# A change to a kernel

A Trainium2 kernel in raw Bass for eight cores. Each change is traced through the code before it is run; then its result is given, and at the end why.

## The inputs

From the reference program:

~~~python
D_MODEL = 1024
BATCH = 4
SEQ = 8192
DEPTH = 1
Q_BLOCK = 128
EPS = 1e-6
FOX_WIDTH = D_MODEL // 2
FOX_HEAD_DIM = 64
FOX_HEADS = FOX_WIDTH // FOX_HEAD_DIM
S5_WIDTH = D_MODEL // 2
S5_GROUP = 16
S5_GROUPS = S5_WIDTH // S5_GROUP
S5_STATE = 64
DT_MIN = 1e-3
DT_MAX = 1e-1
PROJ_SIZES = (FOX_WIDTH, FOX_WIDTH, FOX_WIDTH, FOX_HEADS, FOX_WIDTH,
              S5_WIDTH, S5_WIDTH,
              D_MODEL, D_MODEL)
PROJ_WIDTH = sum(PROJ_SIZES)
def setup_inputs(seed: int = 0) -> dict:
    key = jax.random.key(seed)
    ks = jax.random.split(key, 24)
    D, L, G, P, Cg = D_MODEL, DEPTH, S5_GROUPS, S5_STATE, S5_GROUP
    f32 = jnp.float32
    def nrm(k, shape, fan_in, s=1.0):
        return s * jax.random.normal(k, shape, f32) * fan_in ** -0.5
    x = jax.random.normal(ks[0], (BATCH, SEQ, D), f32)
    c = jax.random.normal(ks[1], (BATCH, D), f32)
    w_ada = nrm(ks[2], (L, D, 3 * D), D, 0.3)
    b_ada = 0.02 * jax.random.normal(ks[3], (L, 3 * D), f32)
    g_norm = 1.0 + 0.05 * jax.random.normal(ks[4], (L, D), f32)
    w_in = nrm(ks[5], (L, D, PROJ_WIDTH), D)
    b_f = 3.0 + 0.5 * jax.random.normal(ks[6], (L, FOX_HEADS), f32)
    n_idx = jnp.arange(P, dtype=f32)
    a_re = -0.5 + 0.01 * jax.random.normal(ks[7], (L, G, P), f32)
    a_im = jnp.broadcast_to(math.pi * n_idx, (L, G, P)) + 0.01 * jax.random.normal(ks[8], (L, G, P), f32)
    log_dt = jax.random.uniform(ks[9], (L, G), f32, math.log(DT_MIN), math.log(DT_MAX))
    b_re = nrm(ks[10], (L, G, P, Cg), 2 * Cg)
    b_im = nrm(ks[11], (L, G, P, Cg), 2 * Cg)
    c_re = nrm(ks[12], (L, G, Cg, P), 2 * P)
    c_im = nrm(ks[13], (L, G, Cg, P), 2 * P)
    d_skip = jax.random.normal(ks[14], (L, S5_WIDTH), f32)
    w_glu = nrm(ks[15], (L, S5_WIDTH, S5_WIDTH), S5_WIDTH)
    b_glu = 0.02 * jax.random.normal(ks[16], (L, S5_WIDTH), f32)
    w_up_a = nrm(ks[17], (L, FOX_WIDTH, D), FOX_WIDTH)
    w_up_b = nrm(ks[18], (L, S5_WIDTH, D), S5_WIDTH)
    w_out = nrm(ks[19], (L, D, D), D)
    g_final = 1.0 + 0.05 * jax.random.normal(ks[20], (D,), f32)
    return {"x": x, "c": c, "w_ada": w_ada, "b_ada": b_ada, "g_norm": g_norm,
            "w_in": w_in, "b_f": b_f, "a_re": a_re, "a_im": a_im, "log_dt": log_dt,
            "b_re": b_re, "b_im": b_im, "c_re": c_re, "c_im": c_im, "d_skip": d_skip,
            "w_glu": w_glu, "b_glu": b_glu, "w_up_a": w_up_a, "w_up_b": w_up_b,
            "w_out": w_out, "g_final": g_final}
~~~

## The kernel

This version passes the check below. Parts that the changes do not touch are left out, as marked.

~~~python
import math
import numpy as np
import ml_dtypes
from contextlib import ExitStack
import concourse.bass as bass
import concourse.mybir as mybir
from concourse.bass_utils import run_bass_kernel_spmd
F32 = mybir.dt.float32
BF16 = mybir.dt.bfloat16
I32 = mybir.dt.int32
AF = mybir.ActivationFunctionType
ALU = mybir.AluOpType
D = 1024
EPS = 1e-6
NCORES = 8
PI = math.pi
C_Q, C_K, C_V, C_F, C_ZA, C_U, C_ZB, C_GA, C_GB = 0, 512, 1024, 1536, 1544, 2056, 2568, 3080, 4104
PW = 5128
GELU_C = 0.7978845608028654
MAGIC = 12582912.0
NCH = 8
NS = 16
T = 8192
KR = 70
TPI = 6.283
# ... lines 26 to 28 left out
    def __init__(self, sem):
        self.sem = sem
        self.n = 0
    def inc(self, ins):
        ins.then_inc(self.sem, 1)
        self.n += 1
        return self.n
def build(NB=8):
    nc = bass.Bass("TRN2", target_bir_lowering=False)
    K = Ctx()
    K.nc = nc
    def din(name, shape, dt=F32):
        return nc.dram_tensor(name, list(shape), dt, kind="ExternalInput").ap()
    def dscr(name, shape, dt):
        return nc.dram_tensor(name, list(shape), dt, kind="Internal").ap()
    K.x = din("x", [T, D])
    K.cT = din("cT", [128, 8])
    K.w_ada = din("w_ada", [D, 3 * D])
    K.bada_col = din("bada_col", [128, 24])
    K.bgate_rep = din("bgate_rep", [128, D])
    K.gn_col = din("gn_col", [128, 8])
    K.w_in = din("w_in", [D, PW])
    K.bf_rep = din("bf_rep", [128, 32])
    K.w_glu = din("w_glu", [512, 512])
    K.bglu_col = din("bglu_col", [128, 4])
    K.w_up_a = din("w_up_a", [512, D])
    K.w_up_b = din("w_up_b", [512, D])
    K.w_out = din("w_out", [D, D])
    K.gfin_rep = din("gfin_rep", [128, D])
    K.s5_lam = din("s5_lam", [32, 2, 2, 64])
    K.s5_ldt = din("s5_ldt", [128, 32])
    K.s5_b = din("s5_b", [128, 32, 16])
    K.s5_bs = din("s5_bs", [128, 32, 16])
    K.s5_c = din("s5_c", [512, 2, 2, 64])
    K.s5_d = din("s5_d", [128, 32])
    K.ident_b = din("ident_b", [128, 128], BF16)
    K.ident_f = din("ident_f", [128, 128])
    K.perm_in = din("perm_b", [128, 128], BF16)
    K.tri_in = din("tri_f", [128, 128])
    K.msk_in = din("msk_b", [128, 128], BF16)
    K.tmask = din("tmask", [128, 128])
    K.nvec = din("nvec", [128, 512])
    K.ones_in = din("ones_rows", [3, T], BF16)
    K.first_in = din("first", [128, 2])
    K.out = nc.dram_tensor("out", [T // 2, D], F32, kind="ExternalOutput").ap()
    K.hT_d = dscr("hT_d", [NCH, 128, 8, 512], BF16)
    K.K_d = dscr("K_d", [8, KR, T], BF16)
    K.Q_d = dscr("Q_d", [8, KR, T // 2], BF16)
    K.V_d = dscr("V_d", [8, 128, 64, 65], BF16)
    K.yaT_d = dscr("yaT_d", [NCH, 128, 4, 512], BF16)
    K.U_d = dscr("U_d", [32, 16, 16, 512], BF16)
    K.M_d = dscr("M_d", [32, 128, 10, 128], BF16)
    K.tab_d = dscr("tab_d", [32, 128, 2, 512], BF16)
    K.y_d = dscr("y_d", [8, 512, 512], BF16)
    K.wo_d = dscr("wo_d", [128, 8, D], BF16)
    with ExitStack() as es:
        K.sem = lambda name: es.enter_context(nc.semaphore(name))
        def sb(name, shape, dt=F32, stack=es):
            return stack.enter_context(nc.sbuf_tensor(name, list(shape), dt))
        def ps(name, shape, dt=F32, stack=es):
            return stack.enter_context(nc.psum_tensor(name, list(shape), dt))
        K.sb = sb
        K.ps = ps
        K.cst = sb("cst", [128, 4])
        K.id_b = sb("id_b", [128, 128], BF16)
        K.id_f = sb("id_f", [128, 128])
        K.perm = sb("perm", [128, 128], BF16)
        K.tri = sb("tri", [128, 128])
        K.msk = sb("msk", [128, 128], BF16)
        K.ones_f = sb("ones_f", [128, 128])
        K.first = sb("first_s", [128, 2])
        K.modc = sb("modc", [128, 16])
        K.acol = sb("acol", [128, 8])
        K.phi = sb("phi", [128, 32])
        K.mag16 = sb("mag16", [128, 32])
# ... lines 104 to 119 left out
def setup(K):
    nc = K.nc
    pe, act, dve, pool, sp = nc.tensor, nc.scalar, nc.vector, nc.gpsimd, nc.sync
    NE = 24
    with ExitStack() as st:
        def sb(name, shape, dt=F32):
            return K.sb(name, shape, dt, st)
        def ps(name, shape, dt=F32):
            return K.ps(name, shape, dt, st)
# ... lines 129 to 183 left out
        N_ADA = 12
        NPQ = 40
# ... lines 186 to 294 left out
        def pool_prog():
            for dst, c0, w in ((K.wk, C_K, 512), (K.wu, C_U, 512), (K.wv, C_V, 512), (K.wf, C_F, 8), (K.wq, C_Q, 512)):
                pool.dma_start(out=dst[:], in_=K.w_in[:, c0:c0 + w].rearrange("(kc p) n -> p kc n", p=128)).then_inc(K.s_wp, 16)
            for i in range(NPQ):
                pool.wait_ge(s_u, i + 1)
                dst = P23[:, :, i, :] if i < 23 else Q17[:, :, i - 23, :]
                pool.tensor_tensor(out=dst, in0=u1[i % 2][:], in1=u2[i % 2][:], op=ALU.add).then_inc(s_pq, 1)
            for b in range(8):
                if b >= 2:
                    pool.wait_ge(s_m[b % 2], 16 * (b // 2))
                if b == 0:
                    pool.wait_ge(s_pq, NPQ)
                pool.tensor_copy(out=M4[b % 2][:, :, 6:8, :].rearrange("p g m q -> p g (m q)"),
                                 in_=Q17[:, 4 * b:4 * b + 4, 1:17, :].rearrange("p g a c -> p g (a c)")).then_inc(s_ca, 1)
        def dve_prog():
            v = Chain(s_v)
            def step(ins):
                v.inc(ins)
                dve.wait_ge(s_v, v.n)
            def reduce_angle(t, ti, tf, x, shift):
                step(dve.tensor_scalar(out=t, in0=x, scalar1=1.0 / (2 * PI), scalar2=64.5 + shift / (2 * PI), op0=ALU.mult, op1=ALU.add))
                step(dve.tensor_copy(out=ti, in_=t))
                step(dve.tensor_copy(out=tf, in_=ti))
                step(dve.tensor_tensor(out=t, in0=t, in1=tf, op=ALU.subtract))
                step(dve.tensor_scalar(out=t, in0=t, scalar1=0.0, scalar2=None, op0=ALU.is_lt))
                step(dve.tensor_tensor(out=tf, in0=tf, in1=t, op=ALU.subtract))
                step(dve.tensor_scalar(out=tf, in0=tf, scalar1=-2 * PI, scalar2=128 * PI + shift, op0=ALU.mult, op1=ALU.add))
                step(dve.tensor_tensor(out=t, in0=x, in1=tf, op=ALU.add))
                dve.tensor_scalar(out=t, in0=t, scalar1=3.14159, scalar2=-3.14159, op0=ALU.min, op1=ALU.max).then_inc(s_arg, 1)
# ... lines 324 to 414 left out
            for b in range(8):
                if b >= 2:
                    dve.wait_ge(s_m[b % 2], 16 * (b // 2))
                M = M4[b % 2]
# ... lines 419 to 440 left out
        def sb(name, shape, dt=F32):
            return K.sb(name, shape, dt, st)
# ... lines 443 to 473 left out
        def act_prog():
            for b in range(8):
                if b >= 2:
                    act.wait_ge(s_st[b % 2], 16 * (b // 2))
                act.wait_ge(s_arg, 2 * b + 1)
                act.activation(out=tcs[b % 2][:, :, 1, :], in_=rr[b % 2][:], func=AF.Sin, scale=TPI).then_inc(s_fun, 1)
                act.wait_ge(s_arg, 2 * b + 2)
                act.activation(out=tcs[b % 2][:, :, 0, :], in_=ra[b % 2][:], func=AF.Sin, scale=-2 * PI, bias=K.cst[:, 2:3]).then_inc(s_fun, 1)
        def dve_prog():
            v = Chain(s_v)
            def step(ins):
                v.inc(ins)
                dve.wait_ge(s_v, v.n)
# ... lines 487 to 512 left out
def proj(K):
    nc = K.nc
    pe, act, dve, pool, sp = nc.tensor, nc.scalar, nc.vector, nc.gpsimd, nc.sync
    with ExitStack() as st:
        def sb(name, shape, dt=F32):
            return K.sb(name, shape, dt, st)
        def ps(name, shape, dt=F32):
            return K.ps(name, shape, dt, st)
# ... lines 521 to 533 left out
        PS_ = sb("p_pairs", [128, 8, 32])
        EX = sb("p_before", [128, 8, 32])
        G = sb("p_G", [128, 4, 8, 16])
# ... lines 537 to 539 left out
        R = hn[0][:, 0:3, 0:512].rearrange("p r (q n) -> p r q n", q=4)
        RN = hn[1][:, 0:3, 0:512].rearrange("p r (q n) -> p r q n", q=4)
        ptr = [ps(f"p_ptr{i}", [128, 2, 512], BF16) for i in range(2)]
        PF = [ps(f"p_pf{i}", [128, 512]) for i in range(5)]
# ... lines 544 to 548 left out
        s_c = K.sem("p_const")
# ... lines 550 to 556 left out
        s_pf = K.sem("p_pf")
# ... lines 558 to 574 left out
        def n_act(i):
            return i // 2 + 1
        def n_dve(i):
            return (i + 1) // 2
# ... lines 579 to 598 left out
        def pool_prog():
            for i in range(2):
                mm = pool.memset(Vs[i][:, :, :, 64:65], 1.0)
            mm.then_inc(s_one, 1)
            pool.wait_ge(s_one, 1)
            for s in range(NS):
                h_t = hT[s % 2]
                if s % 2 == 1:
                    pool.wait_ge(s_hTa, 2 * (s + 1))
                    pool.wait_ge(s_hTd, 2 * (s + 1))
                    pool.dma_start(out=K.hT_d[s // 2], in_=h_t[:]).then_inc(s_hst[s % 2], 16)
                i = at[("K", s, 3)]
                pool.wait_ge(s_pfa, n_act(i))
                pool.wait_ge(s_pfd, n_dve(i))
                for half in range(2):
                    pool.dma_start(out=K.K_d.rearrange("(f a) r n -> a r f n", a=2)[half, 0:64, :, s * 512:(s + 1) * 512],
                                   in_=Ks[s % 2][half * 64:half * 64 + 64]).then_inc(s_kst[s % 2], 16)
                i = at[("V", s, 3)]
                pool.wait_ge(s_pfa, n_act(i))
                pool.wait_ge(s_pfd, n_dve(i))
                pool.dma_start(out=K.V_d[:, :, s * 4:s * 4 + 4, :].rearrange("h p t e -> p h t e"), in_=Vs[s % 2][:]).then_inc(s_vst[s % 2], 16)
                if s % 2 == 1:
                    b = s // 2
                    i = at[("Q", s, 3)]
                    pool.wait_ge(s_pfa, n_act(i))
                    pool.wait_ge(s_pfd, n_dve(i))
                    for half in range(2):
                        pool.dma_start(out=K.Q_d.rearrange("(f a) r n -> a r f n", a=2)[half, 0:64, :, b * 512:(b + 1) * 512],
                                       in_=Qs[b % 2][half * 64:half * 64 + 64]).then_inc(s_qst[b % 2], 16)
            for i in range(2):
                pool.wait_ge(s_kst[i], 32 * 8)
                pool.wait_ge(s_vst[i], 16 * 8)
                pool.wait_ge(s_qst[i], 32 * 4)
            pool.wait_ge(s_hst[1], 16 * 8)
# ... lines 633 to 695 left out
            def copy(dst, src, scale):
                return act.activation(out=dst, in_=src, func=AF.Copy, scale=scale)
            def norm(s):
                x_t = xt[s % 2]
                act.wait_ge(s_x[s % 2], 16 * (s // 2 + 1))
                for t in range(4):
                    if s + t >= 1:
                        act.wait_ge(s_sq, 5 * s + t)
                    act.activation(out=junk[:], in_=x_t[:, t, :], func=AF.Square, accum_out=ss[s % 2][:, t:t + 1]).then_inc(s_sq, 1)
                act.wait_ge(s_sq, 5 * s + 4)
                if s >= 2:
                    act.wait_ge(s_hn, s - 1)
                act.activation(out=rstd[s % 2][:], in_=ss[s % 2][:], func=AF.Sqrt, scale=1.0 / D, bias=K.cst[:, 0:1]).then_inc(s_sq, 1)
# ... lines 709 to 767 left out
        def dve_prog():
            v = Chain(s_v)
            def step(ins):
                v.inc(ins)
                dve.wait_ge(s_v, v.n)
            def copy(dst, src, scale):
                if isinstance(scale, float) and scale == 1.0:
                    return dve.tensor_copy(out=dst, in_=src)
                return dve.tensor_scalar(out=dst, in0=src, scalar1=scale, scalar2=None, op0=ALU.mult)
            def norm(s):
                dve.wait_ge(s_sq, 5 * s + 5)
                dve.reciprocal(out=rstd[s % 2][:], in_=rstd[s % 2][:]).then_inc(s_rs, 1)
                dve.wait_ge(s_rs, s + 1)
                if s >= 2:
                    dve.wait_ge(s_tr, 4 * (s - 1))
                for t in range(4):
                    mm = dve.tensor_scalar(out=hn[s % 2][:, t, :], in0=xt[s % 2][:, t, :], scalar1=rstd[s % 2][:, t:t + 1], scalar2=None, op0=ALU.mult)
                mm.then_inc(s_hn, 1)
            def turned(s, k):
                n = 4 * s + k
                dve.wait_ge(s_tr, n + 1)
                if k == 1 and s >= 2:
                    i = at[("V", s - 2, 3)] + (4 if s % 2 else 0)
                    dve.wait_ge(s_pf, i + 1)
                    dve.wait_ge(s_f, s - 1)
                    if s % 2 == 1:
# ... lines 794 to 799 left out
            def block(s):
                o, ch = s % 2, s // 2
                for j, key in enumerate(uses[at[("K", s, 0)]:at[("V", s, 3)] + 1 + (4 if o else 0)]):
# ... lines 803 to 805 left out
                    if i % 2 == 1:
                        dve.wait_ge(s_pf, i + 1)
                        if kind == "K":
                            if s >= 2:
# ... lines 810 to 831 left out
            step(dve.memset(EX[:, :, 0:1], 0.0))
            dve.wait_ge(s_c, 16)
            norm(0)
            norm(1)
# ... lines 836 to 847 left out
            def by_pair(tile, q, o):
                return tile[:, q].rearrange("p h (c o t) -> p h c o t", c=2, o=2)[:, :, :, o, :]
            def pairs(tile, q):
                return tile[:, :, q * 8:(q + 1) * 8].rearrange("p h (c t) -> p h c t", c=2)
# ... lines 852 to 881 left out
def attn_tiles():
    tiles = []
    for g in range(NCH):
        for h in range(8):
            for kt in range(8 * g):
                tiles.append((g, h, [(kt, 0, 4, 0, False)]))
            P, O = 8 * g, 8 * g + 4
# ... lines 889 to 894 left out
DVE_OPS = {"h": 2, "T": 1, "t1": 1, "t2": 1, "x": 4, "arg": 4, "yo": 1, "nat": 4, "za": 2, "zb": 3, "ua": 1, "ub": 2, "o": 1, "fin": 5}
def plan():
    W = Ctx()
    tiles = attn_tiles()
    W.tiles = tiles
    W.NSLOT = len(tiles) // 2
    W.first = [next(i for i, t in enumerate(tiles) if t[0] * 8 + t[1] == u) for u in range(64)]
    W.last = [W.first[u + 1] - 1 if u + 1 < 64 else len(tiles) - 1 for u in range(64)]
# ... lines 903 to 925 left out
    due = {}
    W.units, W.bank, W.start, W.end = [], {}, {}, {}
    W.before = {}
    W.mm_at = []
    slot, credit = 4, 0.0
    on_bank = [None] * 8
    n_mm = []
    pending = list(order)
    def rate(s):
        return (0.22 if s < 250 else 0.24) if s <= W.NSLOT else 0.95
    n = 0
    while pending or turned:
        if turned and (slot >= turned[0][0] or not pending):
            keys = turned.pop(0)
            slot = max(slot, keys[0])
            pending = keys[1] + pending
        key = pending.pop(0)
        kind = key[0]
        late = slot > W.NSLOT + 1
        bank = n % 2 if not late else min(range(8), key=lambda i: (due[on_bank[i]] if on_bank[i] else -1, i))
# ... lines 946 to 972 left out
        W.end[key] = e
        W.units.append(key)
        W.bank[key] = bank
# ... lines 976 to 1015 left out
    W.n_mm = n_mm
    dve = [e for _, e in sorted(enumerate(dve), key=lambda t: (t[1][0], t[1][1], t[0]))]
    act = [e for _, e in sorted(enumerate(act), key=lambda t: (t[1][0], t[1][1], t[0]))]
    W.end_slot = max(dve[-1][0], act[-1][0], len(n_mm)) + 1
    W.dve_at = [[k for s, _, k in dve if s == a] for a in range(W.end_slot + 1)]
    W.act_at = [[k for s, _, k in act if s == a] for a in range(W.end_slot + 1)]
    W.d1, W.dn, W.an = {}, {}, {}
    c = 0
    for _, _, key in dve:
        W.d1[key] = c + 1
        c += DVE_OPS[key[0]]
        W.dn[key] = c
    for i, (_, _, key) in enumerate(act):
        W.an[key] = i + 1
    W.pf = {key: i + 1 for i, key in enumerate(W.units)}
    return W
def stage2(K):
    nc = K.nc
    pe, act, dve, pool, sp = nc.tensor, nc.scalar, nc.vector, nc.gpsimd, nc.sync
    W = plan()
    tiles, NSLOT, first, last = W.tiles, W.NSLOT, W.first, W.last
    NKV = 4
    with ExitStack() as st:
        def sb(name, shape, dt=F32):
            return K.sb(name, shape, dt, st)
        def ps(name, shape, dt=F32):
            return K.ps(name, shape, dt, st)
        Kc = [sb(f"a_K{i}", [KR, 1024], BF16) for i in range(NKV)]
        Vc = [sb(f"a_V{i}", [128, 8, 65], BF16) for i in range(NKV)]
        Qb = [sb(f"a_Q{i}", [KR, 512], BF16) for i in range(3)]
        pT = [sb(f"a_pT{i}", [128, 1024], BF16) for i in range(3)]
        rec = [sb(f"a_rec{i}", [128, 4]) for i in range(2)]
# ... lines 1048 to 1053 left out
        wua = sb("z_wua", [128, 4, 1024], BF16)
        wub = sb("z_wub", [128, 4, 1024], BF16)
        wgl = sb("z_wgl", [128, 4, 512], BF16)
        wo = sb("z_wo", [128, 8, 1024], BF16)
        hTb = [sb(f"z_hT{i}", [128, 8, 512], BF16) for i in range(2)]
# ... lines 1059 to 1064 left out
        thb = [sb(f"z_th{i}", [128, 512], BF16) for i in range(4)]
        tmp = [sb(f"z_t{i}", [128, 512]) for i in range(4)]
        xj = [sb(f"z_x{i}", [128, D]) for i in range(4)]
        junk = sb("z_junk", [128, D], BF16)
        gfin = sb("z_gfin", [128, D])
        bgl = sb("z_bgl", [128, 4])
        ss2 = [sb(f"z_ss{i}", [128, 4]) for i in range(2)]
        rstd = [sb(f"z_rstd{i}", [128, 4]) for i in range(2)]
        yo = [sb(f"q_y{i}", [128, 512], BF16) for i in range(2)]
        h1 = hTb[1][:].rearrange("p k n -> p (k n)")
        U = [h1[:, i * 1024:(i + 1) * 1024].rearrange("p (d n) -> p d n", d=2) for i in range(2)]
        tb = [h1[:, 2048 + i * 1024:2048 + (i + 1) * 1024].rearrange("p (c n) -> p c n", c=2) for i in range(2)]
        m1 = merged[:].rearrange("p k n -> p (k n)")
        M = [m1[:, i * 1280:(i + 1) * 1280].rearrange("p (m q) -> p m q", m=10) for i in range(2)]
        X = [m1[:, 2560 + i * 512:2560 + (i + 1) * 512].rearrange("p (w n) -> p w n", w=2) for i in range(2)]
        t1, t2 = xj[0][:, 0:512], xj[0][:, 512:1024]
        Z, th5 = xj[1][:, 0:512], xj[1][:, 512:1024]
        xs = [xj[2][:, 0:512], xj[3][:, 0:512]]
        x2 = [xj[2][:, 512:1024], xj[3][:, 512:1024]]
        S = [ps(f"a_S{i}", [128, 1024]) for i in range(2)]
        O = [ps(f"a_O{i}", [128, 512]) for i in range(2)]
        PD = [ps(f"z_pf{i}", [128, 512]) for i in range(2)]
        banks = [PD[0][:], PD[1][:], S[0][:, 0:512], S[0][:, 512:1024], S[1][:, 0:512], S[1][:, 512:1024], O[0][:], O[1][:]]
        s_kv = [K.sem(f"a_kv{i}") for i in range(NKV)]
        s_q = [K.sem(f"a_q{i}") for i in range(3)]
        s_qk = K.sem("a_qk")
        s_exp = K.sem("a_exp")
        s_pv = K.sem("a_pv")
        s_yst = K.sem("a_yst")
        s_pf = K.sem("z_pe")
        s_act = K.sem("z_act")
        s_dve = K.sem("z_dve")
        s_M = [K.sem(f"q_M{i}") for i in range(2)]
        s_y5 = [K.sem(f"q_st{i}") for i in range(2)]
        s_wz = K.sem("z_wz")
        s_wg = K.sem("z_wg")
        s_wu = K.sem("z_wu")
        s_wo = K.sem("z_wo")
        s_c = K.sem("z_const")
        s_bgl = K.sem("z_bgl")
        s_h = [K.sem(f"z_h{i}") for i in range(2)]
        s_ya = K.sem("z_ya")
        s_yb = K.sem("z_yb")
        s_x = [K.sem(f"z_x{i}") for i in range(4)]
        s_out = [K.sem(f"z_out{i}") for i in range(4)]
        pf, an, d1, dn = W.pf, W.an, W.d1, W.dn
        chunks = [(g, h, c) for g in range(NCH) for h in range(8) for c in range(g + 1)]
        chunk_at = {key: i for i, key in enumerate(chunks)}
        chunk_last = [first[g * 8 + h] + 8 * c + 7 if c < g else last[g * 8 + h] for g, h, c in chunks]
        def sp_prog():
            for i, (g, h, c) in enumerate(chunks):
# ... lines 1116 to 1124 left out
                if h == 5 and c == g and g >= 1:
                    sp.wait_ge(s_dve, dn["T", g - 1, 1])
                    sp.dma_start(out=K.yaT_d[g - 1], in_=yaS[:]).then_inc(s_yst, 16)
            sp.wait_ge(s_dve, dn["T", NCH - 1, 1])
            sp.dma_start(out=K.yaT_d[NCH - 1], in_=yaS[:]).then_inc(s_yst, 16)
            for i in range(4):
                sp.wait_ge(s_out[i], 16 * NCH)
        def pool_prog():
            def s5_in(g):
                if g >= 2:
                    pool.wait_ge(s_pf, pf["Y", g - 2])
                    pool.wait_ge(s_dve, dn["x", g - 2])
                pool.dma_start(out=M[g % 2], in_=K.M_d[g]).then_inc(s_M[g % 2], 16)
                pool.dma_start(out=U[g % 2], in_=K.U_d[g].rearrange("(d i) c n -> (i c) d n", d=2)).then_inc(s_M[g % 2], 16)
                pool.dma_start(out=tb[g % 2], in_=K.tab_d[g]).then_inc(s_M[g % 2], 16)
            def weight(dst, src, sem):
                pool.dma_start(out=dst[:], in_=src.rearrange("(kc p) n -> p kc n", p=128)).then_inc(sem, 16)
            def x_in(b, t):
                r0 = (2 * b + 1) * 512 + t * 128
                pool.dma_start(out=xj[t][:], in_=K.x[r0:r0 + 128, :]).then_inc(s_x[t], 16)
            def yb_in(b):
                for fc in range(4):
                    pool.dma_start(out=ybP[:, fc], in_=K.y_d[:, fc * 128:(fc + 1) * 128, b * 64:(b + 1) * 64].rearrange("j p n -> p j n")
                                   ).then_inc(s_yb, 16)
            s5_in(0)
            s5_in(1)
            pool.dma_start(out=bgl[:], in_=K.bglu_col).then_inc(s_c, 16)
            pool.dma_start(out=gfin[:], in_=K.gfin_rep).then_inc(s_c, 16)
            for g in range(2, 34):
                if g < 32:
                    s5_in(g)
                if g == 4:
                    pool.dma_start(out=hTb[0][:], in_=K.hT_d[0]).then_inc(s_h[0], 16)
                    weight(wza, K.w_in[:, C_ZA:C_ZA + 512], s_wz)
                    weight(wzb, K.w_in[:, C_ZB:C_ZB + 512], s_wz)
                    weight(wgl, K.w_glu, s_wz)
                if g == 8:
                    weight(wga, K.w_in[:, C_GA:C_GA + 1024], s_wg)
                    weight(wgb, K.w_in[:, C_GB:C_GB + 1024], s_wg)
                if g == 12:
                    weight(wua, K.w_up_a, s_wu)
                    weight(wub, K.w_up_b, s_wu)
                    pool.dma_start(out=wo[:], in_=K.wo_d).then_inc(s_wo, 16)
                pool.wait_ge(s_dve, dn["yo", g - 2])
                pool.dma_start(out=K.y_d[:, (g - 2) * 16:(g - 1) * 16, :], in_=yo[g % 2][:]).then_inc(s_y5[g % 2], 16)
            for i in range(2):
                pool.wait_ge(s_y5[i], 16 * 16)
            yb_in(0)
            pool.wait_ge(s_yst, 16)
            pool.dma_start(out=yaT[:], in_=K.yaT_d[0]).then_inc(s_ya, 16)
            for t in range(4):
                x_in(0, t)
            for b in range(NCH):
                if b >= 1:
                    for t in range(4):
                        pool.wait_ge(s_dve, dn["fin", b - 1] - 3 + t)
                        n = 4 * (b - 1) + t
                        pool.dma_start(out=K.out[n * 128:(n + 1) * 128, :], in_=xj[t][:]).then_inc(s_out[t], 16)
                if b + 1 < NCH:
                    if b >= 1:
                        pool.wait_ge(s_pf, pf["gb", b - 1, 7])
                    pool.dma_start(out=hTb[(b + 1) % 2][:], in_=K.hT_d[b + 1]).then_inc(s_h[(b + 1) % 2], 16)
                    pool.wait_ge(s_dve, dn["nat", b])
                    yb_in(b + 1)
                    pool.wait_ge(s_dve, dn["za", b, 3])
                    pool.wait_ge(s_yst, 16 * (b + 2))
                    pool.dma_start(out=yaT[:], in_=K.yaT_d[b + 1]).then_inc(s_ya, 16)
# ... lines 1192 to 1196 left out
            for t in range(4):
                pool.wait_ge(s_dve, dn["fin", b] - 3 + t)
                n = 4 * b + t
                pool.dma_start(out=K.out[n * 128:(n + 1) * 128, :], in_=xj[t][:]).then_inc(s_out[t], 16)
        def pe_prog():
# ... lines 1202 to 1225 left out
            def outputs(a):
                pe.wait_ge(s_exp, a + 1)
                for half in range(2):
# ... lines 1229 to 1234 left out
                    if new and u >= 2:
                        pe.wait_ge(s_dve, dn["h", (u - 2) // 8, (u - 2) % 8])
                    o3 = O[u % 2][:, 0:260].rearrange("p (t e) -> p t e", t=4)
                    for j, (kt, i0, nq, off, _) in enumerate(pieces):
# ... lines 1239 to 1243 left out
                    mm.then_inc(s_pv, 1)
            def bank(key):
                if key in W.before:
                    old = W.before[key]
                    if old[0] in ("glu", "ga", "gb"):
                        pe.wait_ge(s_act, an[old])
                    else:
                        old_step = {"S": ("t1",) + old[1:], "W": ("t2",) + old[1:], "Y": ("arg",) + old[1:]}.get(old[0], old)
                        pe.wait_ge(s_dve, d1[old_step])
                elif W.bank[key] >= 2:
                    pe.wait_ge(s_exp, NSLOT)
                    pe.wait_ge(s_dve, dn["h", 7, 7])
                return banks[W.bank[key]]
            def dense():
                for key in W.units:
                    kind = key[0]
                    p = bank(key)
                    if kind in ("S", "W"):
                        g = key[1]
                        w = 0 if kind == "S" else 1
                        pe.wait_ge(s_M[g % 2], 48 * (g // 2 + 1))
                        for d in range(2):
                            u_n = U[g % 2][:, d, :].rearrange("p (o t n) -> p t o n", o=2, n=8)
                            mm = pe.matmul(p, lhsT=M[g % 2][:, 2 * w + d, :], rhs=u_n, start=(d == 0), stop=(d == 1))
                            if d == 1:
                                mm.then_inc(s_pf, 1)
                            yield
                    elif kind == "Y":
                        g = key[1]
                        M_, U_, X_ = M[g % 2], U[g % 2], X[g % 2]
                        pe.matmul(p[:, 0:256], lhsT=M_[:, 4, :], rhs=U_[:, 0, 256:512], start=True, stop=False)
                        yield
                        pe.matmul(p[:, 256:512], lhsT=M_[:, 5, :], rhs=U_[:, 0, 256:512], start=False, stop=False)
                        yield
                        pe.matmul(p[:, 256:512], lhsT=M_[:, 4, :], rhs=U_[:, 1, 256:512], start=False, stop=False)
                        yield
                        pe.wait_ge(s_dve, dn["x", g])
                        for e in range(2):
                            pe.matmul(p[:, e * 256:(e + 1) * 256], lhsT=M_[:, 6 + e, :], rhs=X_[:, 0, :], start=False, stop=False)
                            yield
                            mm = pe.matmul(p[:, e * 256:(e + 1) * 256], lhsT=M_[:, 8 + e, :], rhs=X_[:, 1, :], start=False, stop=(e == 1))
                            if e == 1:
                                mm.then_inc(s_pf, 1)
                            yield
                    elif kind == "T":
                        _, g, w = key
                        pe.wait_ge(s_dve, dn["h", g, 7])
                        pb = p.bitcast(BF16)
                        for i in range(8):
# ... lines 1293 to 1295 left out
                            if i == 7:
                                mm.then_inc(s_pf, 1)
                            yield
                    elif kind == "o":
                        _, b, t, fh = key
                        if t == 0 and fh == 0:
                            pe.wait_ge(s_dve, dn["ub", b, 7])
                            if b == 0:
                                pe.wait_ge(s_wo, 16)
                        for kc in range(8):
                            mm = pe.matmul(p, lhsT=merged[:, kc, t * 128:(t + 1) * 128], rhs=wo[:, kc, fh * 512:(fh + 1) * 512],
                                           start=(kc == 0), stop=(kc == 7))
                            if kc == 7:
                                mm.then_inc(s_pf, 1)
                            yield
                    elif kind in ("glu", "ua", "ub"):
                        _, b, fc = key
                        if kind == "glu" and fc == 0:
                            pe.wait_ge(s_dve, dn["nat", b])
                        if kind == "ua" and fc == 0:
                            pe.wait_ge(s_dve, dn["zb", b, 3])
                            if b == 0:
                                pe.wait_ge(s_wu, 32)
                        wt, y = {"glu": (wgl, ybN), "ua": (wua, yag), "ub": (wub, ybg)}[kind]
                        for kc in range(4):
                            mm = pe.matmul(p, lhsT=wt[:, kc, fc * 128:(fc + 1) * 128], rhs=y[:, kc, :], start=(kc == 0), stop=(kc == 3))
                            if kc == 3:
                                mm.then_inc(s_pf, 1)
                            yield
                    else:
# ... lines 1326 to 1333 left out
                        for kc in range(8):
                            mm = pe.matmul(p, lhsT=wt[:, kc, fc * 128:(fc + 1) * 128], rhs=hTb[b % 2][:, kc, :], start=(kc == 0), stop=(kc == 7))
                            if kc == 7:
                                mm.then_inc(s_pf, 1)
                            yield
            work = dense()
# ... lines 1340 to 1349 left out
        def act_prog():
            def step(key):
                kind = key[0]
                if kind == "s5":
                    g = key[1]
                    act.wait_ge(s_dve, dn["arg", g])
                    if g >= 1:
                        act.wait_ge(s_dve, dn["yo", g - 1])
                    return act.activation(out=th5, in_=x2[g % 2], func=AF.Tanh, scale=GELU_C)
                if kind == "sq":
                    _, b, t = key
                    act.wait_ge(s_dve, dn["o", b, t, 1])
                    if ("sq", b - (t == 0), (t + 3) % 4) in an:
                        act.wait_ge(s_act, an["sq", b - (t == 0), (t + 3) % 4])
                    return act.activation(out=junk[:], in_=xj[t][:], func=AF.Square, accum_out=ss2[b % 2][:, t:t + 1])
                if kind == "rt":
                    b = key[1]
                    act.wait_ge(s_act, an["sq", b, 3])
                    if b >= 2:
                        act.wait_ge(s_dve, dn["fin", b - 2])
                    return act.activation(out=rstd[b % 2][:], in_=ss2[b % 2][:], func=AF.Sqrt, scale=1.0 / D, bias=K.cst[:, 0:1])
                _, b, fc = key
                act.wait_ge(s_pf, pf[key])
                p = banks[W.bank[key]]
                if kind == "za":
                    if fc >= 2:
                        act.wait_ge(s_dve, d1["za", b, fc - 2])
                    elif b >= 1:
                        act.wait_ge(s_dve, dn["ub", b - 1, 7])
                    return act.activation(out=thb[fc % 2][:], in_=p, func=AF.Tanh, scale=0.5)
                if kind == "zb":
                    act.wait_ge(s_dve, d1[("zb", b, fc - 2) if fc >= 2 else ("za", b, fc + 2)])
                    return act.activation(out=thb[fc % 2][:], in_=p, func=AF.Tanh, scale=0.5)
                if kind == "glu":
                    if fc >= 2:
                        act.wait_ge(s_dve, dn["zb", b, fc - 2])
                    elif b >= 1:
                        act.wait_ge(s_dve, dn["ub", b - 1, 7])
                    return act.activation(out=thb[2 + fc % 2][:], in_=p, func=AF.Tanh, scale=0.25, bias=bgl[:, fc:fc + 1])
                act.wait_ge(s_dve, d1["ub", b, fc - 2] if fc >= 2 else dn["zb", b, 3])
                return act.activation(out=thb[2 * (fc % 2) + (0 if kind == "ga" else 1)][:], in_=p, func=AF.Tanh, scale=0.5)
            act.wait_ge(s_bgl, 1)
# ... lines 1392 to 1399 left out
        def dve_prog():
            v = Chain(s_dve)
            def settled(n):
                if v.n > n:
                    dve.wait_ge(s_dve, v.n - n)
            def head(g, h):
                u = g * 8 + h
                dve.wait_ge(s_pv, last[u] + 1)
                o3 = O[u % 2][:, 0:260].rearrange("p (t e) -> p t e", t=4)
                settled(1)
                v.inc(dve.reciprocal(out=rec[u % 2][:], in_=o3[:, :, 64]))
                settled(0)
                if h == 0 and g >= 2:
                    dve.wait_ge(s_pf, pf["T", g - 2, 1])
                v.inc(dve.tensor_tensor(out=yq[g % 2][:, :, h * 64:(h + 1) * 64], in0=o3[:, :, 0:64],
                                        in1=rec[u % 2][:].unsqueeze(2).to_broadcast([128, 4, 64]), op=ALU.mult))
            def turned(g, w):
                key = ("T", g, w)
                dve.wait_ge(s_pf, pf[key])
                if w == 0 and g >= 1:
                    dve.wait_ge(s_yst, 16 * g)
                v.inc(dve.tensor_scalar(out=yaS[:, 2 * w:2 * w + 2, :].rearrange("p f n -> p (f n)"), in0=banks[W.bank[key]].bitcast(BF16),
                                        scalar1=4.0, scalar2=None, op0=ALU.mult))
            def s5_turn(g, w):
                key = ("S" if w == 0 else "W", g)
                dve.wait_ge(s_pf, pf[key])
                settled(0)
                v.inc(dve.tensor_tensor(out=t1 if w == 0 else t2, in0=banks[W.bank[key]], in1=tb[g % 2][:, w, :], op=ALU.mult))
            def s5_scan(g):
                settled(0)
                v.inc(dve.tensor_tensor(out=t1, in0=t1, in1=t2, op=ALU.add))
                settled(0)
                v.inc(dve.tensor_tensor_scan(out=Z, data0=K.mag16[:, g:g + 1].to_broadcast([128, 512]), data1=t1, initial=0.0,
                                             op0=ALU.mult, op1=ALU.add))
                settled(0)
                if g >= 2:
                    dve.wait_ge(s_pf, pf["Y", g - 2])
                z = Z[:, 7:511].rearrange("p (t m) -> p t m", m=8)[:, 0:63:2, :]
                for w in range(2):
                    c = tb[g % 2][:, w, 7:511].rearrange("p (t m) -> p t m", m=8)[:, 0:63:2, :]
                    v.inc(dve.tensor_tensor(out=X[g % 2][:, w, :].rearrange("p (t m) -> p t m", m=8), in0=z, in1=c, op=ALU.mult))
            def s5_arg(g):
                dve.wait_ge(s_pf, pf["Y", g])
                x_, q_ = xs[g % 2], x2[g % 2]
                settled(0)
                v.inc(dve.tensor_copy(out=x_, in_=banks[W.bank["Y", g]]))
                settled(0)
                v.inc(dve.tensor_tensor(out=q_, in0=x_, in1=x_, op=ALU.mult))
                settled(0)
                v.inc(dve.tensor_scalar(out=q_, in0=q_, scalar1=0.044715, scalar2=1.0, op0=ALU.mult, op1=ALU.add))
                settled(0)
                v.inc(dve.tensor_tensor(out=q_, in0=q_, in1=x_, op=ALU.mult))
            def s5_out(g):
                dve.wait_ge(s_act, an["s5", g])
                if g >= 2:
                    dve.wait_ge(s_y5[g % 2], 16 * (g // 2))
                settled(0)
                v.inc(dve.scalar_tensor_tensor(out=yo[g % 2][:].rearrange("p (n e) -> p e n", e=2), in0=th5.rearrange("p (e n) -> p e n", e=2),
                                               scalar=1.0, in1=xs[g % 2].rearrange("p (e n) -> p e n", e=2), op0=ALU.add, op1=ALU.mult))
            def natural(b):
                dve.wait_ge(s_yb, 64 * (b + 1))
                settled(0)
                for fc in range(4):
                    v.inc(dve.tensor_copy(out=ybN[:, fc, :].rearrange("p (n j) -> p j n", j=8), in_=ybP[:, fc]))
            def za(b, fc):
                dve.wait_ge(s_act, an["za", b, fc])
                dve.wait_ge(s_ya, 16 * (b + 1))
                settled(1)
                v.inc(dve.scalar_tensor_tensor(out=tmp[fc % 2][:], in0=thb[fc % 2][:], scalar=1.0, in1=banks[W.bank["za", b, fc]],
                                               op0=ALU.add, op1=ALU.mult))
                settled(0)
                if fc == 0 and b >= 1:
                    dve.wait_ge(s_pf, pf["ub", b - 1, 7])
                v.inc(dve.tensor_tensor(out=yag[:, fc, :], in0=tmp[fc % 2][:], in1=yaT[:, fc, :], op=ALU.mult))
            def zb(b, fc):
                dve.wait_ge(s_act, an["zb", b, fc])
                settled(1)
                v.inc(dve.scalar_tensor_tensor(out=tmp[fc % 2][:], in0=thb[fc % 2][:], scalar=1.0, in1=banks[W.bank["zb", b, fc]],
                                               op0=ALU.add, op1=ALU.mult))
                dve.wait_ge(s_act, an["glu", b, fc])
                settled(1)
                v.inc(dve.scalar_tensor_tensor(out=tmp[2 + fc % 2][:], in0=thb[2 + fc % 2][:], scalar=1.0, in1=ybN[:, fc, :],
                                               op0=ALU.add, op1=ALU.mult))
                settled(0)
                v.inc(dve.tensor_tensor(out=ybg[:, fc, :], in0=tmp[fc % 2][:], in1=tmp[2 + fc % 2][:], op=ALU.mult))
            def up(name, b, fc):
                k = 0 if name == "ua" else 1
                dve.wait_ge(s_pf, pf[name, b, fc])
                dve.wait_ge(s_act, an["ga" if k == 0 else "gb", b, fc])
                settled(1)
# ... lines 1490 to 1492 left out
                if k == 1:
                    settled(0)
                    if fc == 0 and b >= 1:
                        dve.wait_ge(s_pf, pf["o", b - 1, 3, 1])
                    v.inc(dve.tensor_tensor(out=merged[:, fc, :], in0=tmp[2 * (fc % 2)][:], in1=t_[:], op=ALU.add))
            def residual(b, t, fh):
                key = ("o", b, t, fh)
                fs = slice(fh * 512, (fh + 1) * 512)
                dve.wait_ge(s_x[t], 16 * (b + 1))
                dve.wait_ge(s_pf, pf[key])
                v.inc(dve.tensor_tensor(out=xj[t][:, fs], in0=xj[t][:, fs], in1=banks[W.bank[key]], op=ALU.add))
            def final(b):
                dve.wait_ge(s_act, an["rt", b])
                settled(0)
                v.inc(dve.reciprocal(out=rstd[b % 2][:], in_=rstd[b % 2][:]))
                settled(0)
                for t in range(4):
                    v.inc(dve.scalar_tensor_tensor(out=xj[t][:], in0=xj[t][:], scalar=rstd[b % 2][:, t:t + 1], in1=gfin[:],
                                                   op0=ALU.mult, op1=ALU.mult))
            dve.wait_ge(s_c, 32)
            dve.tensor_scalar(out=bgl[:], in0=bgl[:], scalar1=0.5, scalar2=None, op0=ALU.mult).then_inc(s_bgl, 1)
            for a in range(W.end_slot + 1):
                for key in W.dve_at[a]:
                    kind = key[0]
                    n0 = v.n
                    if kind == "h":
                        head(*key[1:])
                    elif kind == "T":
                        turned(*key[1:])
# ... lines 1522 to 1564 left out
def token_rows(jc):
    own = 2 * np.arange(32) + jc
    return own - 1, own
def gather_rows(jc):
    _, own = token_rows(jc)
    return (own[:, None] * 128 + np.arange(128)[None, :]).reshape(-1)
def core_inputs(inp, b, NB=8, jc=0):
# ... lines 1572 to 1582 left out
    s5d = np.tile(d.T[None, :, :], (8, 1, 1)).reshape(128, 32)
    x = np.asarray(inp["x"][b], f).reshape(64, 128, D)
    before, own = token_rows(jc)
# ... lines 1586 to 1614 left out
_NC_CACHE = {}
def kernel(**inputs):
    if 0 not in _NC_CACHE:
        _NC_CACHE[0] = build()
    nc = _NC_CACHE[0]
    in_maps = [core_inputs(inputs, c // 2, 8, c % 2) for c in range(NCORES)]
    res = run_bass_kernel_spmd(nc, in_maps, core_ids=list(range(NCORES)))
    out = np.empty((4, 32, 2, 128, D), np.float32)
    for c in range(NCORES):
        out[c // 2, :, c % 2] = np.asarray(res.results[c]["out"], np.float32).reshape(32, 128, D)
    return out.reshape(4, T, D)
~~~

## The check

Each version is built for the chip and then run in the instruction-level simulator with its race detector on. The run must end, and the outputs must be finite and agree with the reference within bounds. A version can fail by a data race, a semaphore race, a deadlock, NaN or inf, wrong values, a read of memory that it has not written, or a refusal by the build. The simulator fills memory that was never written with NaN and refuses most reads of bytes that still belong to an earlier tile.

## Change 1, to the kernel above

~~~diff
--- before.py
+++ after.py
@@ -932,7 +932,7 @@
     n_mm = []
     pending = list(order)
     def rate(s):
-        return (0.22 if s < 250 else 0.24) if s <= W.NSLOT else 0.95
+        return (0.18 if s < 300 else 0.24) if s <= W.NSLOT else 0.95
     n = 0
     while pending or turned:
         if turned and (slot >= turned[0][0] or not pending):
@@ -1035,6 +1035,7 @@
     W = plan()
     tiles, NSLOT, first, last = W.tiles, W.NSLOT, W.first, W.last
     NKV = 4
+    NSET = 4
     with ExitStack() as st:
         def sb(name, shape, dt=F32):
             return K.sb(name, shape, dt, st)
@@ -1071,12 +1072,14 @@
         ss2 = [sb(f"z_ss{i}", [128, 4]) for i in range(2)]
         rstd = [sb(f"z_rstd{i}", [128, 4]) for i in range(2)]
         yo = [sb(f"q_y{i}", [128, 512], BF16) for i in range(2)]
-        h1 = hTb[1][:].rearrange("p k n -> p (k n)")
-        U = [h1[:, i * 1024:(i + 1) * 1024].rearrange("p (d n) -> p d n", d=2) for i in range(2)]
-        tb = [h1[:, 2048 + i * 1024:2048 + (i + 1) * 1024].rearrange("p (c n) -> p c n", c=2) for i in range(2)]
+        wo1 = wo[:].rearrange("p k n -> p (k n)")
+        homes = [wo1[:, 0:3328], wo1[:, 4096:7424],
+                 wua[:].rearrange("p k n -> p (k n)")[:, 0:3328], wub[:].rearrange("p k n -> p (k n)")[:, 0:3328]]
+        M = [s[:, 0:1280].rearrange("p (m q) -> p m q", m=10) for s in homes]
+        U = [s[:, 1280:2304].rearrange("p (d n) -> p d n", d=2) for s in homes]
+        tb = [s[:, 2304:3328].rearrange("p (c n) -> p c n", c=2) for s in homes]
         m1 = merged[:].rearrange("p k n -> p (k n)")
-        M = [m1[:, i * 1280:(i + 1) * 1280].rearrange("p (m q) -> p m q", m=10) for i in range(2)]
-        X = [m1[:, 2560 + i * 512:2560 + (i + 1) * 512].rearrange("p (w n) -> p w n", w=2) for i in range(2)]
+        X = [m1[:, i * 512:(i + 1) * 512].rearrange("p (w n) -> p w n", w=2) for i in range(2)]
         t1, t2 = xj[0][:, 0:512], xj[0][:, 512:1024]
         Z, th5 = xj[1][:, 0:512], xj[1][:, 512:1024]
         xs = [xj[2][:, 0:512], xj[3][:, 0:512]]
@@ -1094,7 +1097,7 @@
         s_pf = K.sem("z_pe")
         s_act = K.sem("z_act")
         s_dve = K.sem("z_dve")
-        s_M = [K.sem(f"q_M{i}") for i in range(2)]
+        s_M = [K.sem(f"q_M{i}") for i in range(NSET)]
         s_y5 = [K.sem(f"q_st{i}") for i in range(2)]
         s_wz = K.sem("z_wz")
         s_wg = K.sem("z_wg")
@@ -1131,12 +1134,13 @@
                 sp.wait_ge(s_out[i], 16 * NCH)
         def pool_prog():
             def s5_in(g):
-                if g >= 2:
-                    pool.wait_ge(s_pf, pf["Y", g - 2])
-                    pool.wait_ge(s_dve, dn["x", g - 2])
-                pool.dma_start(out=M[g % 2], in_=K.M_d[g]).then_inc(s_M[g % 2], 16)
-                pool.dma_start(out=U[g % 2], in_=K.U_d[g].rearrange("(d i) c n -> (i c) d n", d=2)).then_inc(s_M[g % 2], 16)
-                pool.dma_start(out=tb[g % 2], in_=K.tab_d[g]).then_inc(s_M[g % 2], 16)
+                i = g % NSET
+                if g >= NSET:
+                    pool.wait_ge(s_pf, pf["Y", g - NSET])
+                    pool.wait_ge(s_dve, dn["x", g - NSET])
+                pool.dma_start(out=M[i], in_=K.M_d[g]).then_inc(s_M[i], 16)
+                pool.dma_start(out=U[i], in_=K.U_d[g].rearrange("(d i) c n -> (i c) d n", d=2)).then_inc(s_M[i], 16)
+                pool.dma_start(out=tb[i], in_=K.tab_d[g]).then_inc(s_M[i], 16)
             def weight(dst, src, sem):
                 pool.dma_start(out=dst[:], in_=src.rearrange("(kc p) n -> p kc n", p=128)).then_inc(sem, 16)
             def x_in(b, t):
@@ -1146,30 +1150,36 @@
                 for fc in range(4):
                     pool.dma_start(out=ybP[:, fc], in_=K.y_d[:, fc * 128:(fc + 1) * 128, b * 64:(b + 1) * 64].rearrange("j p n -> p j n")
                                    ).then_inc(s_yb, 16)
-            s5_in(0)
-            s5_in(1)
             pool.dma_start(out=bgl[:], in_=K.bglu_col).then_inc(s_c, 16)
+            for g in range(NSET):
+                s5_in(g)
             pool.dma_start(out=gfin[:], in_=K.gfin_rep).then_inc(s_c, 16)
-            for g in range(2, 34):
-                if g < 32:
-                    s5_in(g)
-                if g == 4:
+            for g in range(32):
+                pool.wait_ge(s_dve, dn["yo", g])
+                pool.dma_start(out=K.y_d[:, g * 16:(g + 1) * 16, :], in_=yo[g % 2][:]).then_inc(s_y5[g % 2], 16)
+                if g + NSET < 32:
+                    s5_in(g + NSET)
+                if g == 6:
                     pool.dma_start(out=hTb[0][:], in_=K.hT_d[0]).then_inc(s_h[0], 16)
                     weight(wza, K.w_in[:, C_ZA:C_ZA + 512], s_wz)
+                if g == 10:
                     weight(wzb, K.w_in[:, C_ZB:C_ZB + 512], s_wz)
                     weight(wgl, K.w_glu, s_wz)
-                if g == 8:
+                if g == 14:
                     weight(wga, K.w_in[:, C_GA:C_GA + 1024], s_wg)
+                if g == 20:
                     weight(wgb, K.w_in[:, C_GB:C_GB + 1024], s_wg)
-                if g == 12:
+                if g == 30:
+                    pool.wait_ge(s_pf, pf["Y", 30])
+                    pool.wait_ge(s_dve, dn["x", 30])
                     weight(wua, K.w_up_a, s_wu)
-                    weight(wub, K.w_up_b, s_wu)
-                    pool.dma_start(out=wo[:], in_=K.wo_d).then_inc(s_wo, 16)
-                pool.wait_ge(s_dve, dn["yo", g - 2])
-                pool.dma_start(out=K.y_d[:, (g - 2) * 16:(g - 1) * 16, :], in_=yo[g % 2][:]).then_inc(s_y5[g % 2], 16)
             for i in range(2):
                 pool.wait_ge(s_y5[i], 16 * 16)
             yb_in(0)
+            pool.wait_ge(s_pf, pf["Y", 31])
+            pool.wait_ge(s_dve, dn["x", 31])
+            weight(wub, K.w_up_b, s_wu)
+            pool.dma_start(out=wo[:], in_=K.wo_d).then_inc(s_wo, 16)
             pool.wait_ge(s_yst, 16)
             pool.dma_start(out=yaT[:], in_=K.yaT_d[0]).then_inc(s_ya, 16)
             for t in range(4):
@@ -1261,16 +1271,16 @@
                     if kind in ("S", "W"):
                         g = key[1]
                         w = 0 if kind == "S" else 1
-                        pe.wait_ge(s_M[g % 2], 48 * (g // 2 + 1))
+                        pe.wait_ge(s_M[g % NSET], 48 * (g // NSET + 1))
                         for d in range(2):
-                            u_n = U[g % 2][:, d, :].rearrange("p (o t n) -> p t o n", o=2, n=8)
-                            mm = pe.matmul(p, lhsT=M[g % 2][:, 2 * w + d, :], rhs=u_n, start=(d == 0), stop=(d == 1))
+                            u_n = U[g % NSET][:, d, :].rearrange("p (o t n) -> p t o n", o=2, n=8)
+                            mm = pe.matmul(p, lhsT=M[g % NSET][:, 2 * w + d, :], rhs=u_n, start=(d == 0), stop=(d == 1))
                             if d == 1:
                                 mm.then_inc(s_pf, 1)
                             yield
                     elif kind == "Y":
                         g = key[1]
-                        M_, U_, X_ = M[g % 2], U[g % 2], X[g % 2]
+                        M_, U_, X_ = M[g % NSET], U[g % NSET], X[g % 2]
                         pe.matmul(p[:, 0:256], lhsT=M_[:, 4, :], rhs=U_[:, 0, 256:512], start=True, stop=False)
                         yield
                         pe.matmul(p[:, 256:512], lhsT=M_[:, 5, :], rhs=U_[:, 0, 256:512], start=False, stop=False)
@@ -1424,7 +1434,7 @@
                 key = ("S" if w == 0 else "W", g)
                 dve.wait_ge(s_pf, pf[key])
                 settled(0)
-                v.inc(dve.tensor_tensor(out=t1 if w == 0 else t2, in0=banks[W.bank[key]], in1=tb[g % 2][:, w, :], op=ALU.mult))
+                v.inc(dve.tensor_tensor(out=t1 if w == 0 else t2, in0=banks[W.bank[key]], in1=tb[g % NSET][:, w, :], op=ALU.mult))
             def s5_scan(g):
                 settled(0)
                 v.inc(dve.tensor_tensor(out=t1, in0=t1, in1=t2, op=ALU.add))
@@ -1436,7 +1446,7 @@
                     dve.wait_ge(s_pf, pf["Y", g - 2])
                 z = Z[:, 7:511].rearrange("p (t m) -> p t m", m=8)[:, 0:63:2, :]
                 for w in range(2):
-                    c = tb[g % 2][:, w, 7:511].rearrange("p (t m) -> p t m", m=8)[:, 0:63:2, :]
+                    c = tb[g % NSET][:, w, 7:511].rearrange("p (t m) -> p t m", m=8)[:, 0:63:2, :]
                     v.inc(dve.tensor_tensor(out=X[g % 2][:, w, :].rearrange("p (t m) -> p t m", m=8), in0=z, in1=c, op=ALU.mult))
             def s5_arg(g):
                 dve.wait_ge(s_pf, pf["Y", g])
@@ -1503,13 +1513,15 @@
                 v.inc(dve.tensor_tensor(out=xj[t][:, fs], in0=xj[t][:, fs], in1=banks[W.bank[key]], op=ALU.add))
             def final(b):
                 dve.wait_ge(s_act, an["rt", b])
+                if b == 0:
+                    dve.wait_ge(s_c, 32)
                 settled(0)
                 v.inc(dve.reciprocal(out=rstd[b % 2][:], in_=rstd[b % 2][:]))
                 settled(0)
                 for t in range(4):
                     v.inc(dve.scalar_tensor_tensor(out=xj[t][:], in0=xj[t][:], scalar=rstd[b % 2][:, t:t + 1], in1=gfin[:],
                                                    op0=ALU.mult, op1=ALU.mult))
-            dve.wait_ge(s_c, 32)
+            dve.wait_ge(s_c, 16)
             dve.tensor_scalar(out=bgl[:], in0=bgl[:], scalar1=0.5, scalar2=None, op0=ALU.mult).then_inc(s_bgl, 1)
             for a in range(W.end_slot + 1):
                 for key in W.dve_at[a]:
~~~

### Trace

1. The hunks in order.
- `rate`: 0.18 below slot 300 instead of 0.22 below 250; alters slot placement of dense units in `plan`.
- `NSET = 4`.
- `M`, `U`, `tb` move from `hTb[1]` and `merged` into four `homes` in `wo`, `wua`, `wub`; `X` moves to columns 0 to 1023 of `merged`.
- `s_M` becomes four semaphores.
- `s5_in` is indexed by `g % NSET`.
- Pool start: `bgl` DMA, four `s5_in`, `gfin` DMA, both constants on `s_c`.
- Pool loop: store `yo` g, then `s5_in(g + 4)`; weight loads move to g = 6, 10, 14, 20, 30; `wub` and `wo` go after the loop.
- PE and DVE use `g % NSET` for `M`, `U`, `tb`.
- `final(0)` gains `wait_ge(s_c, 32)`; the DVE start wait falls from 32 to 16.

2. `rate` affects when units are placed. `W.before`, `W.d1`, `W.dn`, `W.an` and `W.pf` are rebuilt from the resulting lists. The body of `plan` that chooses the slots is partly left out, so the exact new order cannot be written down. Printed consumers still wait through the recomputed numbers. No failure follows from the printed lines.

3. Do the homes fit? M takes columns 0:1280 (10 x 128), U 1280:2304 (2 x 512), tb 2304:3328 (2 x 512). `wua` and `wub` have 4 x 1024 = 4096 columns, so 3328 fits. `wo` has 8192; 0:3328 and 4096:7424 are disjoint and inside. All are BF16 tiles, as before. X takes 0:512 and 512:1024 of `merged`, and nothing else now lives there during S5. No new allocation is made.

4. Does the rotation protect a home? g = 0 to 3 load without waiting into fresh homes. For g = 4, home 0, pool waits `pf["Y", 0]` and `dn["x", 0]`. The PE order S, W, Y makes Y 0 the last reader of M and U, and the multiplies into X are the last DVE readers of tb. For g = 17, home 1, it waits for group 13. The last, g = 31, waits for group 27 into home 3. PE waits `48 * (g // NSET + 1)`: g = 0 gives 48, g = 17 gives 240 (five loads of home 1: 1, 5, 9, 13, 17), g = 31 gives 384 (eight loads). The next three DMAs on one `s_M` start only after Y of the preceding user, which itself followed the full 48-step. So increments of two rounds cannot mix there.

5. Can tb be read by DVE before it lands? `s5_turn` waits on `pf["S", g]`, and PE issued that S only after all three DMAs had counted. That closes it.

6. When do real weights overwrite homes? At g = 30 the queue waits for Y 30 and x 30, then loads `wua`, home 2, whose last group is 30. `s5_in(30)` was issued at g = 26. `wub` (home 3, last group 31) and `wo` (homes 0 and 1, last groups 28 and 29) load after waits on Y 31 and x 31. PE and DVE reach earlier groups first, and `s_pf`, `s_dve` count them. All last readers are covered. PE reads `wua` and `wub` after `wait_ge(s_wu, 32)`, both loads in full, and `wo` after `s_wo` 16.

7. `hTb[1]`: the b = 0 load has no wait on PE, since the wait stands under `if b >= 1`. Nothing in the printed lines uses `hTb[1]` before that load any more, so this became safer. `merged`: DVE writes `ub` for b = 0 after `pf["ub", 0, fc]`, which PE reaches after Y 31 in its in-order stream, given that unit order; the order is in left-out lines.

8. Could the pool order deadlock? Before storing `yo` 0 pool has loaded groups 0 to 3, so `yo` 0 needs nothing later. Before `yo` 17 it has loaded up to 20. `s5_in(g + 4)` waits on Y g and x g, which precede `yo` g. Yo's own wait is `16 * (g // 2)` on `s_y5`: for g = 2, the store of group 0, issued earlier. The `za` path needs `s_ya`, whose load comes after all `yo` stores in both versions, so `za` on DVE must follow `yo` 31; `wza`, `wzb` and `wgl` load by g = 10, `wgb` by g = 20. The wait lines for `s_wz` and `s_wg` are left out, but the totals, 48 and 32, are unchanged. No cycle is seen.

9. `x_in(0, t)` still follows the `s_y5` waits for all stores, hence `yo` 31, which is the last user of xj as scratch. Closed.

10. `s_c`. The lines are:
`pool.dma_start(out=bgl[:], in_=K.bglu_col).then_inc(s_c, 16)`
then `for g in range(NSET): s5_in(g)`, twelve DMAs with no waits because g < NSET, then
`pool.dma_start(out=gfin[:], in_=K.gfin_rep).then_inc(s_c, 16)`.
DVE does `dve.wait_ge(s_c, 16)` and then reads and rewrites `bgl`. Is 16 the same as "`bgl` has landed"? Nothing makes pool wait for `bgl` before issuing `gfin`. Both DMAs can be in flight on one semaphore that runs from 0 to 32.

11. Does the queue order them? The Trainium skill's page "DMA: Bandwidth & Descriptors" says that a DMA is spread over engines that finish independently, each posting +1, and that nothing orders DMAs across the 16 engines. It names this case: two DMAs in flight sharing one semaphore can meet a wait for the first early, and asks for one semaphore per slot in flight. By example, 15 engines may have posted for `bgl` and one fast engine for `gfin`; the count is 16 while one share of `bgl` is still to land. The twelve DMAs between make this less likely in time, but they are not a wait.

12. Does another line close it? The DVE start has no other wait before `bgl`. The `s_c` wait of 32 in `final(0)` comes far later and protects `gfin` only. Before the change the threshold was 32, the total of both DMAs, so no mixture could meet it early. The split of one total into 16 and 32 is what opens the ambiguity. The access behind it, the read and write of `bgl` by `tensor_scalar`, is likewise not ordered after its DMA on every schedule, but the root is a wait that different increments can meet.

13. Weighing. Homes, rotation counts, weight overwrites and pool order close on printed lines; the changed schedule rests partly on left-out lines. The one open fault is the `s_c` threshold of 16, present on every build and met at the first DVE instruction of stage 2. The forecast is that the race detector reports a semaphore race there. The remaining doubt is whether the detector treats two DMAs of the same pool queue as completing in order.

Verdict before the run: it fails with a semaphore race (chance of passing: 17 in 100).

### Result

The version failed with a semaphore race.

~~~text
SemaphoreRace: Pool (I-28673) increments semaphore 190:z_const from 16 to 32 and is not ordered after DVE (I-29092)'s wait for it >= 16, which can be met by Pool (I-28660) (incremented it to 16) and also by this update: on hardware the wait may pass after either.
~~~

## Trying a fix

Step 10 found this fault: semaphore 190, `z_const`, is `s_c`. I-28660 is the `bgl` DMA, I-28673 the `gfin` DMA, and I-29092 the DVE's wait for 16. `gfin` needs its own semaphore, with `final(0)` waiting on that; `bgl` can then start early as intended.

~~~diff
--- before.py
+++ after.py
@@ -1105,4 +1105,5 @@
         s_wo = K.sem("z_wo")
         s_c = K.sem("z_const")
+        s_gf = K.sem("z_gfin")
         s_bgl = K.sem("z_bgl")
         s_h = [K.sem(f"z_h{i}") for i in range(2)]
@@ -1154,5 +1155,5 @@
             for g in range(NSET):
                 s5_in(g)
-            pool.dma_start(out=gfin[:], in_=K.gfin_rep).then_inc(s_c, 16)
+            pool.dma_start(out=gfin[:], in_=K.gfin_rep).then_inc(s_gf, 16)
             for g in range(32):
                 pool.wait_ge(s_dve, dn["yo", g])
@@ -1515,5 +1516,5 @@
                 dve.wait_ge(s_act, an["rt", b])
                 if b == 0:
-                    dve.wait_ge(s_c, 32)
+                    dve.wait_ge(s_gf, 16)
                 settled(0)
                 v.inc(dve.reciprocal(out=rstd[b % 2][:], in_=rstd[b % 2][:]))
~~~

Each constant now has a semaphore whose full total is 16, so neither wait can be met by the other DMA. The patch takes one more semaphore; number 190 in the message, with the few made after it, leaves room below 256. The homes, `s_M` counts and late weight loads closed on the printed lines. What remains is a fault in left-out lines or in the new slot order of `plan` that this early report hid. Chance of passing: 85 in 100.

The patched version passed the check.

The pass confirms that the report on `s_c` is gone and that no second fault lay behind it in the simulator; the patched version was not run on a chip. The patch cures the fault, since each constant now has a semaphore that no other DMA raises. It gives up one semaphore and no overlap: the DVE still starts without waiting for `gfin`. The printed lines show no other place to mend.

## Why change 1 failed

By the message and the Trainium skill's "DMA: Bandwidth & Descriptors", a wait for part of a total proves nothing about one DMA while another, ordered neither after that wait nor after that DMA's completion, may be in flight on the same semaphore. Before the change the wait for 32 was safe, since no mixture reaches the sum before both have landed.

On a chip DVE could scale `bgl` while a share is still missing. The late write would leave unscaled or wrong bias in some partitions. The page reports such stale reads on trn2; the twelve DMAs between make the overlap less likely here (not run).

The trace in hindsight. The forecast was right. Steps 10 to 12 decided it, and they hold. The result settles the doubt left in step 13 for this wait: the detector does not take the increments of these two DMAs of the Pool queue on one semaphore as ordered. The pass of the patched version agrees, in the simulator, with the closures of steps 3 to 9 on homes, rotation and weight loads. Steps 2, 4 and 7 leaned on a unit order from `plan`, which is partly left out, and step 8 left the `s_wz` and `s_wg` waits open because their lines are not printed; the pass bears these out in the simulator, though the lines themselves remain unread.

To carry over. When a change lowers a wait from the total of several DMAs on one semaphore to a partial count, check that the later DMAs cannot help to meet it: for example, they are issued only after that wait, or only after some other wait has shown that the counted DMAs are complete, or they count on another semaphore; issue order on the queue does not make the first 16 belong to the first DMA.
